# A change to a kernel

A Trainium2 kernel in Tile. Each change is traced through the code before it is run; then its result is given, and at the end why.

## The inputs

From the reference program:

~~~python
D_MODEL = 1024
BATCH = 1
SEQ = 1024
DEPTH = 1
DEC_BATCH = 8
DEC_SEQ = 1
PAST_LEN = 8192
PAGE_SIZE = 128
CONF_CH = D_MODEL // 2
CONF_KW = 31
N_HEADS = 4
HEAD_K = 128
HEAD_V = 128
QK_DIM = N_HEADS * HEAD_K
V_DIM = N_HEADS * HEAD_V
QKV_DIM = 2 * QK_DIM + V_DIM
SHORT_KW = 4
CHUNK = 64
D_FF = -(-(8 * D_MODEL) // (3 * 256)) * 256
RMS_EPS = 1e-6
LN_EPS = 1e-5
O_GLU_A = CONF_CH
O_GLU_B = 2 * CONF_CH
O_QKV = O_GLU_B + QKV_DIM
O_Z = O_QKV + V_DIM
O_BETA = O_Z + N_HEADS
O_ALPHA = O_BETA + N_HEADS
O_MERGE_A = O_ALPHA + D_MODEL
IN_DIM = O_MERGE_A + D_MODEL
kernel_name = "hybrid_conformer_gdn_adaln_step"
_first_inputs = setup_inputs
_narrow_inputs = setup_inputs
~~~

The reference program's inputs, by name, type and shape:

~~~text
x_prompt: float32 [1, 1024, 1024]
x_sample: float32 [8, 1, 1024]
c_prompt: float32 [1, 1024]
c_sample: float32 [8, 1024]
state_conformer_conv: float32 [1, 8, 30, 512]
state_short_conv: float32 [1, 8, 3, 1536]
state_delta: float32 [1, 8, 4, 128, 128]
w_ada: float32 [1, 1024, 6144]
b_ada: float32 [1, 6144]
norm1_g: float32 [1, 1024]
w_in: float32 [1, 1024, 5128]
conf_dw_w: float32 [1, 31, 512]
conf_dw_b: float32 [1, 512]
conf_ln_g: float32 [1, 512]
conf_ln_b: float32 [1, 512]
w_conf_out: float32 [1, 512, 1024]
short_conv_w: float32 [1, 4, 1536]
a_log: float32 [1, 4]
dt_bias: float32 [1, 4]
delta_norm_g: float32 [1, 128]
w_delta_out: float32 [1, 512, 1024]
w_merge_out: float32 [1, 1024, 1024]
norm2_g: float32 [1, 1024]
w_ffn_in: float32 [1, 1024, 5632]
w_ffn_out: float32 [1, 2816, 1024]
final_norm_g: float32 [1024]
~~~

## The kernel

This version passes the check below. Parts that the changes do not touch are left out, as marked.

~~~python
from contextlib import ExitStack
import numpy as np
import concourse.bass as bass
import concourse.tile as tile
from concourse import mybir
from concourse._compat import with_exitstack
from concourse.masks import make_identity
F32 = mybir.dt.float32
F32R = mybir.dt.float32r
AF = mybir.ActivationFunctionType
ALU = mybir.AluOpType
AX = mybir.AxisListType
PSUM = bass.MemoryType.PSUM
DRAM = bass.MemoryType.DRAM
P = 128
NP = 1024
NS = 8
T = NP + NS
NCH = T // 3
KD = 8
NH = 4
NCK = 8
KW = 31
SW = 4
NF = 22
RMS_EPS = 1e-6
LN_EPS = 1e-5
FGROUPS = (7, 7, 7, 1)
AHEAD = 3
_PAR = [("g1", 8), ("g2", 8), ("gf", 8), ("bada", 48), ("cdw", 4 * KW), ("cdb", 4),
        ("clg", 4), ("clb", 4), ("scw", 12 * SW), ("dng", 1), ("alog", 4), ("dtb", 4)]
POFF = {}
_o = 0
for _n, _w in _PAR:
    POFF[_n] = (_o, _w)
    _o += _w
NPAR = _o
GLU_A, GLU_B, QT0, KT0, VT0, ZT0, MA0, MB0 = 0, 4, 8, 12, 16, 20, 24, 32
HEAD_ORDER = [KT0 + 1, QT0 + 1, KT0 + 2, QT0 + 2, GLU_B, GLU_A, KT0 + 3, QT0 + 3]
MID_ORDER = [VT0, VT0 + 1, GLU_B + 1, GLU_A + 1, VT0 + 2, VT0 + 3]
TAIL_ORDER = [GLU_B + 2, GLU_A + 2, GLU_B + 3, GLU_A + 3]
ORDER = HEAD_ORDER + MID_ORDER + TAIL_ORDER
CONV = "VPVP"
CRATE = (2, 2, 1, 2)
@with_exitstack
def trunk_step(ctx, tc, I, O):
    nc = tc.nc
    V, A, G, PE, SP = nc.vector, nc.scalar, nc.gpsimd, nc.tensor, nc.sync
    cst = ctx.enter_context(tc.tile_pool(name="cst", bufs=1))
    hp = ctx.enter_context(tc.tile_pool(name="hp", bufs=16))
    dp = ctx.enter_context(tc.tile_pool(name="dp", bufs=12))
    fp = ctx.enter_context(tc.tile_pool(name="fp", bufs=6))
    up = ctx.enter_context(tc.tile_pool(name="up", bufs=2))
    lp = ctx.enter_context(tc.tile_pool(name="lp", bufs=2))
    qp = ctx.enter_context(tc.tile_pool(name="qp", bufs=1))
    wp = ctx.enter_context(tc.tile_pool(name="wp", bufs=2))
    tp = ctx.enter_context(tc.tile_pool(name="tp", bufs=5))
    cp = ctx.enter_context(tc.tile_pool(name="cp", bufs=3))
    sm = ctx.enter_context(tc.tile_pool(name="sm", bufs=2))
    pp = ctx.enter_context(tc.tile_pool(name="pp", bufs=3, space=PSUM))
    pg = ctx.enter_context(tc.tile_pool(name="pg", bufs=4, space=PSUM))
    pk = ctx.enter_context(tc.tile_pool(name="pk", bufs=1, space=PSUM))
    dr = ctx.enter_context(tc.tile_pool(name="dr", bufs=1, space=DRAM))
    def slot_h(name, dt=F32):
        return hp.tile([P, T], dt, tag="h", name=name)
    def slot_d(name, dt=F32):
        return dp.tile([P, T], dt, tag="d", name=name)
    def slot_f(name, dt=F32):
        return fp.tile([P, T], dt, tag="f", name=name)
    def slot_u(name, dt=F32):
        return up.tile([P, NP + KW - 1], dt, tag="u", name=name)
    def slot_l(name, dt=F32):
        return lp.tile([P, T], dt, tag="l", name=name)
    def half(name):
        return tp.tile([P, 512], F32, tag="t", name=name)
    def chunk(name):
        return cp.tile([P, NCH], F32, tag="c", name=name)
    def bank_m(name):
        return pp.tile([P, 512], F32, tag="ps", name=name)
    def bank(name):
        return pg.tile([P, 512], F32, tag="pg", name=name)
    def bank_k(name):
        return pk.tile([P, 512], F32, tag="pk", name=name)
    cT = cst.tile([P, KD, 32], F32, name="cT")
    SP.dma_start(cT, I["cT"])
    x = [slot_d(f"x{k}") for k in range(KD)]
    for k in range(KD):
        SP.dma_start(x[k], I["x"][:, k, :])
    par = cst.tile([P, NPAR], F32, name="par")
    SP.dma_start(par, I["par"])
    wba = slot_u("wba")[:, :KD * 32].rearrange("p (k e) -> p k e", k=KD)
    SP.dma_start(wba, I["wba"])
    ident = cst.tile([P, P], F32, name="ident")
    make_identity(nc, ident)
    ones = cst.tile([P, 32], F32, name="ones")
    V.memset(ones, 1.0)
    sel = cst.tile([P, P], F32, name="sel")
    V.memset(sel, 0.0)
    for g in range(4):
        V.memset(sel[32 * g:32 * g + 1, :], 1.0)
    eps6 = cst.tile([P, 1], F32, name="eps6")
    V.memset(eps6, RMS_EPS)
    eps5 = cst.tile([P, 1], F32, name="eps5")
    V.memset(eps5, LN_EPS)
    A.activation(cT, cT, AF.Silu)
    def pr(name, i, n=1):
        o = POFF[name][0]
        return par[:, o + i:o + i + n]
    mods = cst.tile([P, 6, KD, 9], F32, name="mods")
    SH1, SC1, GT1, SH2, SC2, GT2 = range(6)
    along = []
    def add(gen, rate):
        along.append([gen, 0.0, rate])
    def run(gen):
        for _ in gen:
            pass
        for w in along[:]:
            if w[0] is gen:
                along.remove(w)
    def tick():
        for w in along[:]:
            w[1] += w[2]
            while w[1] >= 1:
                w[1] -= 1
                if next(w[0], along) is along:
                    along.remove(w)
                    break
    def split(dst_hi, dst_lo, src, eng):
        A.activation(dst_hi, src, AF.Copy)
        eng.tensor_tensor(dst_lo, src, dst_hi.bitcast(F32), ALU.subtract)
    win = I["win"]
# ... lines 132 to 151 left out
    class Weights:
        def __init__(self):
            self.loaded, self.ready, self.at = [], [], 0
        def load(self):
            if self.at < len(order) and not self.loaded:
                src, n = order[self.at]
                self.at += 1
                raw = wp.tile([P, 1024], F32, tag="raw", name="raw", bufs=1)
                SP.dma_start(raw[:, :n], src)
                self.loaded.append((raw, n))
        def prepare(self):
            if self.loaded and not self.ready:
                raw, n = self.loaded.pop()
                hi = wp.tile([P, 1024], F32R, tag="hi", name="whi")
                lo = wp.tile([P, 1024], F32R, tag="lo", name="wlo")
                split(hi[:, :n], lo[:, :n], raw[:, :n], G)
                self.ready.append((hi, lo))
                self.load()
        def get(self):
            if not self.ready:
                self.load()
                self.prepare()
            return self.ready.pop()
    W = Weights()
    def passes(w, xs, k, off):
        hi, lo = w
        s = slice(off + k * P, off + k * P + P)
        return ((hi[:, s], xs[k][0]), (hi[:, s], xs[k][1]), (lo[:, s], xs[k][0]))
    def part(ps, w, xs, ks, n, first, last, off=0):
        c = slice(n * NCH, (n + 1) * NCH)
        for k in ks:
            for i, (l, r) in enumerate(passes(w, xs, k, off)):
                PE.matmul(ps[:, :NCH], l, r[:, c], start=k == first and i == 0, stop=k == last and i == 2)
    def product(w, xs, nk, n, off=0, ahead=True):
        ps = bank_m("mm")
        part(ps, w, xs, range(nk), n, 0, nk - 1, off)
        return ps
    def after():
        W.prepare()
        tick()
    def tokens(n):
        return (NS, 0) if n == 0 else (0, n * NCH - NS)
    def rows_sum(srcs, c0, c1):
        w4 = (c1 - c0) // 4
        ps = bank("rs")
        for i, s in enumerate(srcs):
            for g in range(4):
                PE.matmul(ps[32 * g:32 * g + 32, :w4], ones, s[:, c0 + g * w4:c0 + (g + 1) * w4],
                          start=i == 0, stop=i == len(srcs) - 1)
        return ps, w4
    def rows_bcast(dst, rows, c0, w4):
        for g in range(4):
            ps = bank("rb")
            PE.matmul(ps[:, :w4], sel[32 * g:32 * g + 32, :], rows[32 * g:32 * g + 32, :w4],
                      start=True, stop=True)
            A.activation(dst[:, c0 + g * w4:c0 + (g + 1) * w4], ps[:, :w4], AF.Copy)
    def rstd_rows(ps, w4, n, eps):
        r = half("rr")
        A.activation(r[:, :w4], ps[:, :w4], AF.Sqrt, scale=1.0 / n, bias=eps)
        V.reciprocal(r[:, :w4], r[:, :w4])
        return r
    def rstd(dst, srcs, c0, c1, n, eps):
        ps, w4 = rows_sum(srcs, c0, c1)
        rows_bcast(dst, rstd_rows(ps, w4, n, eps), c0, w4)
    def ada_out(ps, n, dsts):
        rw = half("adr")
        A.activation(rw[:, :n], ps[:, :n], AF.Copy)
        for j in range(n // P):
            pt = bank_k("adt")
            PE.transpose(pt[:, :P], rw[:, j * P:(j + 1) * P], ident)
            for g in range(4):
                mod, kt = dsts[g][j]
                V.tensor_scalar(mods[:, mod, kt, :], pt[:, 32 * g:32 * g + 9],
                                pr("bada", mod * KD + kt), None, ALU.add)
    def modulate(xk, r, a_, sh, hi, lo, tmp, c0, c1, small, eng):
        p0 = max(c0, NS)
        V.scalar_tensor_tensor(tmp[:, p0:c1], xk[:, p0:c1], a_[:, 0:1], r[:, p0:c1], ALU.mult, ALU.mult)
        if c0 == 0:
            s = slice(0, NS)
            small.tensor_tensor(tmp[:, s], xk[:, s], r[:, s], ALU.mult)
            small.tensor_tensor(tmp[:, s], tmp[:, s], a_[:, 1:9], ALU.mult)
            small.tensor_tensor(tmp[:, s], tmp[:, s], sh[:, 1:9], ALU.add)
        A.activation(tmp[:, p0:c1], tmp[:, p0:c1], AF.Identity, bias=sh[:, 0:1])
        split(hi[:, c0:c1], lo[:, c0:c1], tmp[:, c0:c1], eng)
# ... lines 236 to 245 left out
    a1 = cst.tile([P, KD, 9], F32, name="a1")
# ... lines 247 to 249 left out
        ps = bank("ada")
# ... lines 251 to 289 left out
    beta = cst.tile([P, NH, 9], F32, name="beta")
    gg = cst.tile([P, 32], F32, name="gg")
    bg = cst.tile([P, NH, 2], F32, name="bg")
    gct, glast, egc, negc, kde, egl = (cst.tile([P, 32], F32, name=n_)
                                       for n_ in ("gct", "glast", "egc", "negc", "kde", "egl"))
    gcd = dr.tile([32, P], F32, name="gcd")
    def gates():
        bar = half("bar")
        A.activation(bar[:, NS:NS + 256], first["ba"][:, NS:NS + 256], AF.Copy)
        A.activation(bar[:32, :NS], first["ba"][:32, :NS], AF.Copy)
        yield
        gt = half("gates")
        bat = gt[:, P + 216:P + 288].rearrange("p (e c) -> p e c", c=9)
        V.memset(bat, 0.0)
        bps = bank("bat")
        for f in range(2):
            PE.transpose(bps[:, f * P:(f + 1) * P], bar[:, NS + f * P:NS + (f + 1) * P], ident)
        PE.transpose(bps[:NS, 256:288], bar[:32, :NS], ident[:32, :32])
        for f in range(2):
            V.tensor_copy(bat[:, :, f:8:2],
# ... lines 310 to 312 left out
        V.memset(triu, 1.0)
        G.affine_select(triu, triu, [[1, P]], ALU.is_ge, 0.0, base=0, channel_multiplier=-1)
        ax, eg_, den, z_, z2_, ser = (gt[:, P + 36 * i:P + 36 * i + 36].rearrange("p (h c) -> p h c", h=NH)
                                      for i in range(6))
        A.activation(beta, bat[:, 0:4, :], AF.Sigmoid)
        V.tensor_tensor(ax, bat[:, 4:8, :], pr("dtb", 0, 4).unsqueeze(2).to_broadcast([P, NH, 9]), ALU.add)
        V.tensor_scalar(eg_, ax, -1.0, None, ALU.mult)
        V.tensor_tensor(eg_, eg_, ax, ALU.min)
        A.activation(eg_, eg_, AF.Exp)
        nea = sm.tile([P, NH], F32, tag="nea", name="nea", bufs=1)
        A.activation(nea, pr("alog", 0, 4), AF.Exp)
        yield
        V.tensor_scalar(den, eg_, 2.0, None, ALU.add)
        V.reciprocal(den, den)
        V.tensor_tensor(z_, eg_, den, ALU.mult)
        V.tensor_tensor(z2_, z_, z_, ALU.mult)
        V.tensor_scalar(ser, z2_, 2.0 / 17, 2.0 / 15, ALU.mult, ALU.add)
        for d in (13, 11, 9, 7, 5, 3, 1):
            V.tensor_tensor(ser, ser, z2_, ALU.mult)
            V.tensor_scalar(ser, ser, 2.0 / d, None, ALU.add)
        V.tensor_tensor(ser, ser, z_, ALU.mult)
        V.scalar_tensor_tensor(ser, ax, 0.0, ser, ALU.max, ALU.add)
        V.tensor_scalar(nea, nea, -1.0, None, ALU.mult)
        V.tensor_tensor(gg.rearrange("p (h c) -> p h c", h=NH), ser[:, :, 0:8],
                        nea.unsqueeze(2).to_broadcast([P, NH, 8]), ALU.mult)
        V.tensor_copy(bg[:, :, 0], beta[:, :, 8])
        V.tensor_tensor(bg[:, :, 1], ser[:, :, 8], nea, ALU.mult)
        yield
        gps = bank("gc")
        PE.matmul(gps[:32, :P], gg, triu, start=True, stop=True)
        gch = half("gcT")
        gcT = gch[:32, :P]
        V.tensor_copy(gcT, gps[:32, :P])
        SP.dma_start(gcd, gcT)
        yield
        gps2 = bank("gct")
        PE.transpose(gps2[:, :32], gcT, ident[:32, :32])
        V.tensor_copy(gct, gps2[:, :32])
        SP.dma_start(glast, gcd[:, P - 1:P].rearrange("c o -> o c").partition_broadcast(P))
        A.activation(egc, gct, AF.Exp)
        V.tensor_scalar(negc, egc, -1.0, None, ALU.mult)
        yield
        V.tensor_tensor(kde, glast, gct, ALU.subtract)
        A.activation(kde, kde, AF.Exp)
        A.activation(egl, glast, AF.Exp)
    xs4 = cst.tile([P, 12, NS, SW], F32, name="xs4")
    SP.dma_start(xs4[:, :, :, 0:3], I["sshort"])
    nsp = cst.tile([P, 12, 3], F32, name="nsp")
    qkv = {}
    def qkv_chunk(R, i, n, ps):
        o, t0 = tokens(n)
        A.activation(R[:, 3 + t0:3 + t0 + NCH - o], ps[:, o:NCH], AF.Copy)
        if n == 0:
            V.tensor_copy(xs4[:, i, :, 3], ps[:, :NS])
    def qkv_done(R, mt):
        i = mt - QT0
        V.tensor_copy(nsp[:, i, :], R[:, NP:NP + 3])
        acc = (slot_d if mt < VT0 else slot_f)("cv")
        V.tensor_scalar(acc[:, :NP], R[:, 0:NP], pr("scw", i * SW), None, ALU.mult)
        for t in range(1, SW):
            V.scalar_tensor_tensor(acc[:, :NP], R[:, t:t + NP], pr("scw", i * SW + t), acc[:, :NP],
                                   ALU.mult, ALU.add)
        A.activation(acc[:, :NP], acc[:, :NP], AF.Silu)
        qkv[mt] = acc
    def raw_tile():
        R = slot_f("R")
        V.memset(R[:, 0:3], 0.0)
        return R
    def qkv_tile(mt):
        w = W.get()
        R = raw_tile()
        for n in range(3):
            qkv_chunk(R, mt - QT0, n, product(w, hs, KD, n))
            after()
        qkv_done(R, mt)
    sk, rq, rqe, wj = (cst.tile([P, 32], F32, name=n_) for n_ in ("sk", "rq", "rqe", "wj"))
    ss = cst.tile([P, NH, 2, 8], F32, name="ss")
    pd = dr.tile([P, NCK, 3, NH * P], F32, name="pd")
    md, xd, ud = (dr.tile([4, NH, NCK, 32, 32], F32, name=n_) for n_ in ("md", "xd", "ud"))
    kT, MT = {}, {}
    def diag(t_, r, cols, base=0):
        return t_[r, base:base + NP].rearrange("p (c i) -> p c i", c=NCK)[:, :, cols]
    def blk(t_, c4):
        return t_[:, c4:c4 + 4].unsqueeze(2).to_broadcast([P, 4, P])
    def c4v(ap):
        return ap.rearrange("p (c e) -> p c e", c=4)
    def prep(h):
        kh, qh = qkv[KT0 + h], qkv[QT0 + h]
        kT[h] = kh
        nps = bank("ns")
        for i, s in enumerate((kh, qh)):
            t_ = slot_f("nsq")
            A.activation(t_[:, :NP], s[:, :NP], AF.Square)
            for g in range(4):
                PE.matmul(nps[32 * g:32 * g + 32, i * 256:(i + 1) * 256], ones, t_[:, g * 256:(g + 1) * 256],
                          start=True, stop=True)
        SP.dma_start(pd[:, :, 0, h * P:(h + 1) * P], qh[:, :NP].rearrange("p (c e) -> p c e", c=NCK))
        rw = half("nr")
        A.activation(rw, nps, AF.Copy)
        yield
        ntp = bank("nt")
        for i in range(4):
            PE.transpose(ntp[:, i * P:(i + 1) * P], rw[:, i * P:(i + 1) * P], ident)
        V.tensor_copy(ss[:, h].rearrange("p i (g f) -> p i f g", f=2),
                      ntp.rearrange("p (i f g e) -> p i f g e", i=2, f=2, g=4)[:, :, :, :, 0])
        hc = slice(8 * h, 8 * h + 8)
        A.activation(sk[:, hc], ss[:, h, 0, :], AF.Sqrt, bias=eps6)
        A.activation(rq[:, hc], ss[:, h, 1, :], AF.Sqrt, bias=eps6)
        V.reciprocal(rq[:, hc], rq[:, hc])
        V.tensor_scalar(rq[:, hc], rq[:, hc], float(P) ** -0.5, None, ALU.mult)
        V.tensor_tensor(rqe[:, hc], rq[:, hc], egc[:, hc], ALU.mult)
        V.tensor_scalar(wj[:, hc], ss[:, h, 0, :], RMS_EPS, None, ALU.add)
        V.reciprocal(wj[:, hc], wj[:, hc])
        V.tensor_tensor(wj[:, hc], wj[:, hc], beta[:, h, 0:8], ALU.mult)
        Mh = slot_d(f"M{h}")
        MT[h] = Mh
        yield
        for hf in range(2):
            c0 = 8 * h + 4 * hf
            em = half("em")
            SP.dma_start(em, gcd[c0:c0 + 4, :].rearrange("c t -> (c t)").partition_broadcast(P))
            V.tensor_tensor(c4v(em), c4v(em), blk(gct, c0), ALU.subtract)
            G.affine_select(c4v(em), c4v(em), [[0, 4], [1, P]], ALU.is_ge, -1.0e4, base=0,
                            channel_multiplier=-1)
            A.activation(em, em, AF.Exp)
            mp, qps = bank("mp"), bank("qp")
            for c in range(4):
                cs = slice((4 * hf + c) * P, (4 * hf + c + 1) * P)
                b_ = slice(c * P, (c + 1) * P)
                PE.matmul(mp[:, b_], kh[:, cs], kh[:, cs], start=True, stop=True)
                PE.matmul(qps[:, b_], kh[:, cs], qh[:, cs], start=True, stop=True)
            pt_ = half("pt")
            V.tensor_tensor(pt_, qps, em, ALU.mult)
            SP.dma_start(pd[:, 4 * hf:4 * hf + 4, 1, h * P:(h + 1) * P], c4v(pt_))
            for c in range(4):
                cs = slice(NS + (4 * hf + c) * P, NS + (4 * hf + c + 1) * P)
                b_ = slice(c * P, (c + 1) * P)
                V.scalar_tensor_tensor(Mh[:, cs], mp[:, b_], wj[:, c0 + c:c0 + c + 1], em[:, b_],
                                       ALU.mult, ALU.mult)
            yield
        for a in range(4):
            r = slice(32 * a, 32 * a + 32)
            SP.dma_start(md[a, h].rearrange("c p i -> p c i"), diag(Mh, r, r, NS))
    def prep_v(h):
        vh = qkv[VT0 + h]
        for hf in range(2):
            c0 = 8 * h + 4 * hf
            vp = bank("vp")
            for c in range(4):
                cs = slice((4 * hf + c) * P, (4 * hf + c + 1) * P)
                PE.transpose(vp[:, c * P:(c + 1) * P], vh[:, cs], ident)
            for c in range(4):
                cs = slice((4 * hf + c) * P, (4 * hf + c + 1) * P)
                A.activation(vh[:, cs], vp[:, c * P:(c + 1) * P], AF.Copy, scale=sk[:, c0 + c:c0 + c + 1])
            yield
        SP.dma_start(pd[:, :, 2, h * P:(h + 1) * P], vh[:, :NP].rearrange("p (c e) -> p c e", c=NCK))
    us = slot_f("us")[:, :4 * NS * KW].rearrange("p (m b t) -> p m b t", m=4, b=NS)
    SP.dma_start(us[:, :, :, 0:KW - 1], I["sconf"])
    ca, sgm = {}, {}
    def glu_gate(m):
        w = W.get()
        sgm[m] = [chunk("sgm") for _ in range(3)]
        for n in range(3):
            ps = product(w, hs, KD, n)
            A.activation(sgm[m][n], ps[:, :NCH], AF.Sigmoid)
            after()
    def glu_value(m):
        w = W.get()
        u = slot_u("u")
        for n in range(3):
            ps = product(w, hs, KD, n)
            o, t0 = tokens(n)
            V.tensor_tensor(u[:, t0:t0 + NCH - o], ps[:, o:NCH], sgm[m][n][:, o:], ALU.mult)
            if n == 0:
                V.tensor_tensor(us[:, m, :, KW - 1], ps[:, :NS], sgm[m][n][:, :NS], ALU.mult)
            after()
        SP.dma_start(O["ncp"][:, m, :], u[:, NP - 30:NP])
        ca[m] = slot_f("ca")
        return long_conv(m, u, ca[m])
    def long_conv(m, u, acc):
        def w(d):
            return pr("cdw", m * KW + KW - 1 - d)
        if CONV[m] == "V":
            V.tensor_scalar(acc[:, NS:T], u[:, 0:NP], w(0), pr("cdb", m), ALU.mult, ALU.add)
            yield
            for d in range(1, KW):
                V.scalar_tensor_tensor(acc[:, NS + d:T], u[:, 0:NP - d], w(d), acc[:, NS + d:T], ALU.mult, ALU.add)
                yield
        else:
            A.activation(acc[:, NS:T], u[:, 0:NP], AF.Identity, scale=w(0), bias=pr("cdb", m))
            yield
            t_ = slot_f("ct")
            for d in range(1, KW):
                for b in (512, d):
                    e = NP if b == 512 else 512
                    A.activation(t_[:, b:e], u[:, b - d:e - d], AF.Copy, scale=w(d))
                    G.tensor_tensor(acc[:, NS + b:NS + e], acc[:, NS + b:NS + e], t_[:, b:e], ALU.add)
                    yield
        t_ = half("cs")
        t3 = t_[:, :NS * KW].rearrange("p (b t) -> p b t", b=NS)
        V.tensor_tensor(t3, us[:, m], pr("cdw", m * KW, KW).unsqueeze(1).to_broadcast([P, NS, KW]), ALU.mult)
        V.tensor_reduce(acc[:, 0:NS], t3, AX.X, ALU.add)
        V.tensor_scalar(acc[:, 0:NS], acc[:, 0:NS], pr("cdb", m), None, ALU.add)
    R0 = raw_tile()
    for n in range(3):
        qkv_chunk(R0, KT0 - QT0, n, first["k"][n])
    Rq = raw_tile()
    for n in range(2):
        qkv_chunk(Rq, 0, n, first["q"][n])
    qkv_chunk(Rq, 0, 2, product(first["w2"], hs, KD, 2))
    qkv_done(R0, KT0)
    qkv_done(Rq, QT0)
    convs = {}
    def tile_of(t):
        if t >= VT0:
            qkv_tile(t)
            works[t] = prep_v(t - VT0)
            add(works[t], 1)
        elif t >= QT0:
            qkv_tile(t)
            if t == KT0 + 1:
                add(prep(0), 1)
            if t < KT0:
                works[t] = prep(t - QT0)
                add(works[t], 1)
        elif t >= GLU_B:
            glu_gate(t - GLU_B)
        else:
            m = t - GLU_A
            convs[m] = glu_value(m)
            add(convs[m], CRATE[m])
    works = {}
    add(gates(), 2)
    for t in HEAD_ORDER:
        tile_of(t)
    run(works[QT0 + 3])
    D, X, Tm = slot_d("D"), slot_d("X"), slot_d("Xt")
    SP.dma_start(D[:, :1024], md.rearrange("a h c p i -> (a h c) (p i)"))
    V.memset(X[:, :1024], 0.0)
    X3 = X[:, :1024].rearrange("p (i e) -> p i e", i=32)
    D3 = D[:, :1024].rearrange("p (j i) -> p j i", j=32)
    V.memset(X[:, 0:1024:33], 1.0)
    T3 = Tm[:, :1024].rearrange("p (i e) -> p i e", i=32)
    for j in range(31):
        n = 31 - j
        V.tensor_tensor(T3[:, :n, :j + 1], D3[:, j, j + 1:].unsqueeze(2).to_broadcast([P, n, j + 1]),
                        X3[:, j, :j + 1].unsqueeze(1).to_broadcast([P, n, j + 1]), ALU.mult)
        V.tensor_tensor(X3[:, j + 1:, :j + 1], X3[:, j + 1:, :j + 1], T3[:, :n, :j + 1], ALU.subtract)
    V.tensor_copy(T3, X3.rearrange("p i e -> p e i"))
    TT = []
    for h in range(NH):
        t_ = slot_d(f"TT{h}")
        V.memset(t_[:, :NP], 0.0)
        TT.append(t_)
    flat = "a h c p i -> (a h c) (p i)"
    SP.dma_start(xd.rearrange(flat), X[:, :1024])
    SP.dma_start(ud.rearrange(flat), Tm[:, :1024])
    for h in range(NH):
        for a in range(4):
            r = slice(32 * a, 32 * a + 32)
            SP.dma_start(diag(MT[h], r, r, NS), xd[a, h].rearrange("c p i -> p c i"))
            SP.dma_start(diag(TT[h], r, r), ud[a, h].rearrange("c p i -> p c i"))
    for t in MID_ORDER:
        tile_of(t)
    run(works[VT0 + 3])
    def cm(t_, r, cols, c):
        return t_[r, NS + c * P + cols.start:NS + c * P + cols.stop]
    def ct(t_, r, cols, c):
        return t_[r, c * P + cols.start:c * P + cols.stop]
    def c8v(ap):
        return ap.rearrange("p (c i) -> p c i", c=NCK)
    def b8(t_, r, h, n):
        return t_[r, (h % (512 // (8 * n))) * 8 * n:(h % (512 // (8 * n)) + 1) * 8 * n]
    def mm8(ps, r, h, n, lhsT, rhs):
        for c in range(NCK):
            PE.matmul(b8(ps, r, h, n)[:, c * n:(c + 1) * n], lhsT(c), rhs(c), start=True, stop=True)
    def rr(b):
        return slice(64 * b, 64 * b + 32), slice(64 * b + 32, 64 * b + 64)
    w32 = [(bank("w32"), half("W32")) for _ in range(2)]
    for hp2 in range(2):
        wps, Wt = w32[hp2]
# ... lines 594 to 597 left out
        for b in range(2):
            r1 = rr(b)[1]
            A.activation(Wt[r1, :], wps[r1, :], AF.Copy)
    for hp2 in range(2):
        wps, Wt = w32[hp2]
        zps = bank("z32")
        for h in (2 * hp2, 2 * hp2 + 1):
            for b in range(2):
                r0, r1 = rr(b)
                wb = b8(Wt, r1, h, 32)
                mm8(zps, r0, h, 32, lambda c: wb[:, c * 32:c * 32 + 32], lambda c: ct(TT[h], r1, r1, c))
                if b == 0:
                    mm8(zps, r1, h, 32, lambda c: ct(TT[h], r1, r1, c), lambda c: wb[:, c * 32:c * 32 + 32])
        for h in (2 * hp2, 2 * hp2 + 1):
            for b in range(2):
                r0, r1 = rr(b)
                A.activation(diag(TT[h], r0, r1), c8v(b8(zps, r0, h, 32)), AF.Copy, scale=-1.0)
                if b == 0:
                    V.tensor_scalar(diag(MT[h], r1, r0, NS), c8v(b8(zps, r1, h, 32)), -1.0, None, ALU.mult)
                    V.memset(diag(MT[h], r0, r1, NS), 0.0)
    s0, s1 = slice(0, 64), slice(64, 128)
    w64 = []
    for h in range(NH):
        ps = bank("w64")
        Wt = half("W64")
        mm8(ps, s1, h, 64, lambda c: cm(MT[h], s0, s1, c), lambda c: cm(MT[h], s0, s0, c))
        A.activation(Wt[s1, :], ps[s1, :], AF.Copy)
        w64.append((ps, Wt))
    for h in range(NH):
        ps, Wt = w64[h]
        mm8(ps, s0, h, 64, lambda c: Wt[s1, c * 64:c * 64 + 64], lambda c: ct(TT[h], s1, s1, c))
        A.activation(diag(TT[h], s0, s1), c8v(ps[s0, :]), AF.Copy, scale=-1.0)
    S = cst.tile([P, 512], F32, name="S")
    oss = cst.tile([P, 32], F32, name="oss")
    ov = [MT[h][:, NS:T] for h in range(NH)]
    oss3 = oss.rearrange("p (h c) -> p h c", h=NH)
    def h4(ap):
        return ap.rearrange("p (h e) -> p h e", h=NH)
    def load_chunk(c):
        ld = slot_l("ld")
        SP.dma_start(ld[:, :1024], pd[:, c, 1:3, :].rearrange("p i e -> p (i e)"))
        qc = None
        if c:
            qc = qp.tile([P, 512], F32, tag="qc", name="qc")
            SP.dma_start(qc, pd[:, c, 0, :])
        return ld[:, 0:512], ld[:, 512:1024], qc
    def keys(c):
        kps = bank_k("kp")
        for h in range(NH):
            PE.transpose(kps[:, h * P:(h + 1) * P], kT[h][:, c * P:(c + 1) * P], ident)
        kd = qp.tile([P, 512], F32, tag="kd", name="kd")
        V.tensor_tensor(h4(kd), h4(kps), kde[:, c:32:8].unsqueeze(2).to_broadcast([P, NH, P]), ALU.mult)
        return kd
    nxt = load_chunk(0)
    for c in range(NCK):
        cs = slice(c * P, (c + 1) * P)
        hs4 = [slice(h * P, (h + 1) * P) for h in range(NH)]
        def col(t_, h):
            return t_[:, 8 * h + c:8 * h + c + 1]
        pc, vc, qc = nxt
        if c:
            ks, qs = bank("ks"), bank("qs")
            t1 = half("t1")
            for h, e in enumerate(hs4):
                PE.matmul(ks[:, e], kT[h][:, cs], S[:, e], start=True, stop=True)
                V.scalar_tensor_tensor(vc[:, e], ks[:, e], col(negc, h), vc[:, e], ALU.mult, ALU.add)
            for h, e in enumerate(hs4):
                PE.matmul(qs[:, e], qc[:, e], S[:, e], start=True, stop=True)
                A.activation(t1[:, e], qs[:, e], AF.Copy, scale=col(rqe, h))
        kd = keys(c)
        ty = bank("ty")
        vh = half("vh")
        for h, e in enumerate(hs4):
            PE.matmul(ty[:, e], TT[h][:, cs], vc[:, e], start=True, stop=True)
            A.activation(vh[:, e], ty[:, e], AF.Copy, scale=col(wj, h))
        ds_ = bank("ds")
        for h, e in enumerate(hs4):
            PE.matmul(ds_[:, e], kd[:, e], vh[:, e], start=True, stop=True)
            if c:
                V.scalar_tensor_tensor(S[:, e], S[:, e], col(egl, h), ds_[:, e], ALU.mult, ALU.add)
            else:
                V.tensor_copy(S[:, e], ds_[:, e])
        if c + 1 < NCK:
            nxt = load_chunk(c + 1)
        po = bank("po")
        for h, e in enumerate(hs4):
            PE.matmul(po[:, e], pc[:, e], vh[:, e], start=True, stop=True)
        for h, e in enumerate(hs4):
            if c:
                V.scalar_tensor_tensor(ov[h][:, cs], po[:, e], col(rq, h), t1[:, e], ALU.mult, ALU.add)
            else:
                V.tensor_scalar(ov[h][:, cs], po[:, e], col(rq, h), None, ALU.mult)
        osq = half("osq")
        for h, e in enumerate(hs4):
            A.activation(osq[:, e], ov[h][:, cs], AF.Square)
        V.tensor_reduce(oss3[:, :, c], h4(osq), AX.X, ALU.add)
    SP.dma_start(O["ndp"], S)
    SP.dma_start(O["nsp"], nsp)
    for t in TAIL_ORDER:
        tile_of(t)
    SP.dma_start(O["ncs"], us[:, :, :, 1:KW])
    def ada_rest():
        for i, mod in enumerate((GT1, SC2, SH2, GT2)):
            ps = bank("ada")
            for k in range(KD):
                raw = wp.tile([P, 1024], F32, tag="aw", name="aw", bufs=1)
                SP.dma_start(raw, I["wada2"][i, k])
                yield
                for g in range(4):
                    PE.matmul(ps[32 * g:32 * g + 32, :256], cT[:, k, :], raw[:, g * 256:(g + 1) * 256],
                              start=k == 0, stop=k == KD - 1)
            ada_out(ps, 256, [[(mod, 2 * g), (mod, 2 * g + 1)] for g in range(4)])
    oTs = cst.tile([P, NH, NS], F32, name="oTs")
    def sample():
        SP.dma_start(O["nss"], xs4[:, :, :, 1:4])
        sch = half("sc")
        sc = sch[:, :12 * NS * SW].rearrange("p (m b t) -> p m b t", m=12, b=NS)
        scw = pr("scw", 0, 12 * SW).rearrange("p (m t) -> p m t", t=SW).unsqueeze(2)
        for m in range(12):
            V.tensor_tensor(sc[:, m], xs4[:, m], scw[:, m].to_broadcast([P, NS, SW]), ALU.mult)
        ys = sm.tile([P, 12, NS], F32, tag="ys", name="ys", bufs=1)
        V.tensor_reduce(ys, sc, AX.X, ALU.add)
        A.activation(ys, ys, AF.Silu)
        srow = sm.tile([P, 8], F32, tag="srow", name="srow", bufs=1)
        V.memset(srow, 0.0)
        for h in range(NH):
            SP.dma_start(srow[32 * h:32 * h + 8, 0:2], bg[:8, h, :])
        yield
        pads = half("pads")
        V.memset(pads, 0.0)
        pad3 = pads.rearrange("p (i r) -> p i r", r=32)
        V.tensor_copy(pad3[:, 0:12, :NS], ys)
        yield
        pkt = bank("pkt")
        for i, src in enumerate((4, 0, 8)):
            for h in range(NH):
                PE.matmul(pkt[32 * h:32 * h + 32, i * P:(i + 1) * P], pad3[:, src + h, :], ident,
                          start=True, stop=True)
        smr = slot_l("smr")
        kr, vn, egs, scr, qr, vr, os_, dg = (smr[:, i * P:(i + 1) * P] for i in range(8))
        V.tensor_copy(kr, pkt[:, 0:P])
        V.tensor_copy(qr, pkt[:, P:2 * P])
        V.tensor_copy(vr, pkt[:, 2 * P:3 * P])
        yield
        skq = bank("skq")
        for h in range(NH):
            kq = half("kq")
            V.memset(kq, 0.0)
            V.tensor_copy(kq[:, 0:232:33], ys[:, 4 + h, :])
            V.tensor_copy(kq[:, 256:488:33], ys[:, h, :])
            kq4 = kq.rearrange("p (i b r) -> p i b r", i=2, b=NS)
            st = slot_l("sd")
            SP.dma_start(st[:, :1024], I["sdelta"][:, h, :])
            yield
            for i in range(2):
                for b in range(NS):
# ... lines 754 to 761 left out
        rk2 = sm.tile([P, 2], F32, tag="rk2", name="rk2", bufs=1)
        A.activation(rk2, srow[:, 2:4], AF.Sqrt, bias=eps6)
        V.reciprocal(rk2, rk2)
        V.tensor_scalar(rk2[:, 1:2], rk2[:, 1:2], float(P) ** -0.5, None, ALU.mult)
        sg = sm.tile([P, 4], F32, tag="sg", name="sg", bufs=1)
        A.activation(sg[:, 0:1], srow[:, 1:2], AF.Exp)
        yield
        V.scalar_tensor_tensor(sg[:, 1:2], sg[:, 0:1], -1.0, rk2[:, 0:1], ALU.mult, ALU.mult)
        V.scalar_tensor_tensor(vn, skq[:, 0:P], sg[:, 1:2], vr, ALU.mult, ALU.add)
        V.tensor_scalar(vn, vn, srow[:, 0:1], None, ALU.mult)
        V.tensor_tensor(sg[:, 2:3], srow[:, 4:5], rk2[:, 0:1], ALU.mult)
        V.tensor_tensor(sg[:, 2:3], sg[:, 2:3], rk2[:, 1:2], ALU.mult)
        V.tensor_tensor(sg[:, 3:4], sg[:, 0:1], rk2[:, 1:2], ALU.mult)
        V.tensor_scalar(os_, vn, sg[:, 2:3], None, ALU.mult)
        V.scalar_tensor_tensor(os_, skq[:, P:2 * P], sg[:, 3:4], os_, ALU.mult, ALU.add)
        V.tensor_tensor(scr, os_, os_, ALU.mult)
        sos = sm.tile([P, 1], F32, tag="sos", name="sos", bufs=1)
        V.tensor_reduce(sos, scr, AX.X, ALU.add)
        A.activation(sos, sos, AF.Sqrt, scale=1.0 / P, bias=eps6)
        V.reciprocal(sos, sos)
        V.tensor_scalar(os_, os_, sos[:, 0:1], None, ALU.mult)
        yield
        ops = bank("ops")
        PE.transpose(ops[:, :P], os_, ident)
        V.tensor_copy(oTs, ops[:, :P].rearrange("p (h r) -> p h r", h=NH)[:, :, :NS])
        V.tensor_scalar(kr, kr, rk2[:, 0:1], None, ALU.mult)
        V.tensor_scalar(dg, ident, sg[:, 0:1], None, ALU.mult)
        V.memset(scr, 1.0)
        hot = sm.tile([P, NS], F32, tag="hot", name="hot", bufs=1)
# ... lines 791 to 813 left out
        ps, w4 = rows_sum(cc, 0, T)
# ... lines 815 to 820 left out
        ps = bank("rs")
# ... lines 822 to 847 left out
        t_ = slot_d("ta")
# ... lines 849 to 857 left out
    ro = cst.tile([P, 32], F32, name="ro")
    A.activation(ro, oss, AF.Sqrt, scale=1.0 / P, bias=eps6)
# ... lines 860 to 863 left out
        for hf in range(2):
# ... lines 865 to 893 left out
        hi, lo = sl("oh", F32R), sl("ol", F32R)
# ... lines 895 to 897 left out
    def merge_gate(m):
        w = W.get()
        sbs[m] = slot_f("sb")
        for n in range(3):
            ps = product(w, hs, KD, n)
            A.activation(sbs[m][:, n * NCH:(n + 1) * NCH], ps[:, :NCH], AF.Sigmoid)
            after()
    def second(m, w):
        for n in range(3):
            ps = product(w, os2, 4, n, off=(m % 2) * 512)
            c = slice(n * NCH, (n + 1) * NCH)
            V.tensor_tensor(sbs[m][:, c], sbs[m][:, c], ps[:, :NCH], ALU.mult)
            V.tensor_tensor(ta[m][:, c], ta[m][:, c], sbs[m][:, c], ALU.add)
            if n == 1:
                after()
    def merged(m):
        hi, lo = slot_h("mh", F32R), slot_h("ml", F32R)
        for n in range(3):
            c = slice(n * NCH, (n + 1) * NCH)
            split(hi[:, c], lo[:, c], ta[m][:, c], V)
        ms.append((hi, lo))
# ... lines 919 to 931 left out
    def residual(xk, ps, gate, n):
        o, _ = tokens(n)
        a, b = n * NCH + o, (n + 1) * NCH
        V.scalar_tensor_tensor(xk[:, a:b], ps[:, o:NCH], gate[:, 0:1], xk[:, a:b], ALU.mult, ALU.add)
        if n == 0:
            t_ = sm.tile([P, NS], F32, tag="rs8", name="rs8")
            V.tensor_tensor(t_, ps[:, :NS], gate[:, 1:9], ALU.mult)
            V.tensor_tensor(xk[:, :NS], xk[:, :NS], t_, ALU.add)
# ... lines 940 to 957 left out
        hi, lo = slot_h("h2h", F32R), slot_h("h2l", F32R)
# ... lines 959 to 1000 left out
_OUTS = {"y": (P, KD, T), "ncp": (P, 4, 30), "ncs": (P, 4, NS, 30), "nsp": (P, 12, 3), "nss": (P, 12, NS, 3),
         "ndp": (P, NH * P), "nds": (P, NH, NS * P)}
def _layout(i):
    def f(a):
        return np.asarray(a)
    def cols(v, n):
        return f(v).reshape(n, P).T
    def tiles(w, mt=P):
        w = f(w)
        k, n = w.shape
        return np.ascontiguousarray(
            w.reshape(k // P, P, n // mt, mt).transpose(2, 1, 0, 3).reshape(n // mt, P, (k // P) * mt))
# ... lines 1013 to 1053 left out
def kernel(**inputs):
# ... lines 1055 to 1058 left out
    arrays, I, O = {}, {}, {}
    for n, a in _layout(inputs).items():
        arrays[f"in_{n}_dram"] = a
        I[n] = nc.dram_tensor(f"in_{n}_dram", a.shape, mybir.dt.from_np(a.dtype), kind="ExternalInput").ap()
    for n, s in _OUTS.items():
        O[n] = nc.dram_tensor(f"out_{n}_dram", s, F32, kind="ExternalOutput").ap()
# ... lines 1065 to 1080 left out
~~~

## The check

Each version is built for the chip and then run in the instruction-level simulator with its race detector on. The run must end, and the outputs must be finite and agree with the reference within bounds. A version can fail by a data race, a semaphore race, a deadlock, NaN or inf, wrong values, a read of memory that it has not written, or a refusal by the build. The simulator fills memory that was never written with NaN and refuses most reads of bytes that still belong to an earlier tile. Tile gives a tile its slot at its first write; tiles of one tag take their slots in the order in which the code first writes them, while other ready work may be reordered; a deadlock over slots is found when the kernel is built.

## Change 1, to the kernel above

~~~diff
--- before.py
+++ after.py
@@ -36,12 +36,12 @@
     _o += _w
 NPAR = _o
 GLU_A, GLU_B, QT0, KT0, VT0, ZT0, MA0, MB0 = 0, 4, 8, 12, 16, 20, 24, 32
-HEAD_ORDER = [KT0 + 1, QT0 + 1, KT0 + 2, QT0 + 2, GLU_B, GLU_A, KT0 + 3, QT0 + 3]
-MID_ORDER = [VT0, VT0 + 1, GLU_B + 1, GLU_A + 1, VT0 + 2, VT0 + 3]
-TAIL_ORDER = [GLU_B + 2, GLU_A + 2, GLU_B + 3, GLU_A + 3]
+HEAD_ORDER = [KT0 + 1, QT0 + 1, KT0 + 2, QT0 + 2, KT0 + 3]
+MID_ORDER = [QT0 + 3] + [VT0 + h for h in range(NH)]
+TAIL_ORDER = [t for m in range(4) for t in (GLU_B + m, GLU_A + m)]
 ORDER = HEAD_ORDER + MID_ORDER + TAIL_ORDER
 CONV = "VPVP"
-CRATE = (2, 2, 1, 2)
+CRATE = (1, 2, 1, 2)
 @with_exitstack
 def trunk_step(ctx, tc, I, O):
     nc = tc.nc
@@ -368,10 +368,18 @@
         i = mt - QT0
         V.tensor_copy(nsp[:, i, :], R[:, NP:NP + 3])
         acc = (slot_d if mt < VT0 else slot_f)("cv")
-        V.tensor_scalar(acc[:, :NP], R[:, 0:NP], pr("scw", i * SW), None, ALU.mult)
-        for t in range(1, SW):
-            V.scalar_tensor_tensor(acc[:, :NP], R[:, t:t + NP], pr("scw", i * SW + t), acc[:, :NP],
-                                   ALU.mult, ALU.add)
+        if mt not in MID_ORDER:
+            V.tensor_scalar(acc[:, :NP], R[:, 0:NP], pr("scw", i * SW), None, ALU.mult)
+            for t in range(1, SW):
+                V.scalar_tensor_tensor(acc[:, :NP], R[:, t:t + NP], pr("scw", i * SW + t), acc[:, :NP],
+                                       ALU.mult, ALU.add)
+        else:
+            t_ = slot_l("ct")
+            A.activation(acc[:, :NP], R[:, 0:NP], AF.Copy, scale=pr("scw", i * SW))
+            for t in range(1, SW):
+                for b in (0, 512):
+                    A.activation(t_[:, b:b + 512], R[:, t + b:t + b + 512], AF.Copy, scale=pr("scw", i * SW + t))
+                    G.tensor_tensor(acc[:, b:b + 512], acc[:, b:b + 512], t_[:, b:b + 512], ALU.add)
         A.activation(acc[:, :NP], acc[:, :NP], AF.Silu)
         qkv[mt] = acc
     def raw_tile():
@@ -396,63 +404,74 @@
         return t_[:, c4:c4 + 4].unsqueeze(2).to_broadcast([P, 4, P])
     def c4v(ap):
         return ap.rearrange("p (c e) -> p c e", c=4)
-    def prep(h):
-        kh, qh = qkv[KT0 + h], qkv[QT0 + h]
+    def norms(h, i, s):
+        nps = bank("ns")
+        t_ = slot_f("nsq")
+        A.activation(t_[:, :NP], s[:, :NP], AF.Square)
+        for g in range(4):
+            PE.matmul(nps[32 * g:32 * g + 32, :256], ones, t_[:, g * 256:(g + 1) * 256], start=True, stop=True)
+        rw = half("nr")
+        A.activation(rw[:, :256], nps[:, :256], AF.Copy)
+        yield
+        ntp = bank("nt")
+        for f in range(2):
+            PE.transpose(ntp[:, f * P:(f + 1) * P], rw[:, f * P:(f + 1) * P], ident)
+        V.tensor_copy(ss[:, h, i].rearrange("p (g f) -> p f g", f=2),
+                      ntp[:, :256].rearrange("p (f g e) -> p f g e", f=2, g=4)[:, :, :, 0])
+    ems = {}
+    def prep_k(h):
+        kh = qkv[KT0 + h]
         kT[h] = kh
-        nps = bank("ns")
-        for i, s in enumerate((kh, qh)):
-            t_ = slot_f("nsq")
-            A.activation(t_[:, :NP], s[:, :NP], AF.Square)
-            for g in range(4):
-                PE.matmul(nps[32 * g:32 * g + 32, i * 256:(i + 1) * 256], ones, t_[:, g * 256:(g + 1) * 256],
-                          start=True, stop=True)
-        SP.dma_start(pd[:, :, 0, h * P:(h + 1) * P], qh[:, :NP].rearrange("p (c e) -> p c e", c=NCK))
-        rw = half("nr")
-        A.activation(rw, nps, AF.Copy)
-        yield
-        ntp = bank("nt")
-        for i in range(4):
-            PE.transpose(ntp[:, i * P:(i + 1) * P], rw[:, i * P:(i + 1) * P], ident)
-        V.tensor_copy(ss[:, h].rearrange("p i (g f) -> p i f g", f=2),
-                      ntp.rearrange("p (i f g e) -> p i f g e", i=2, f=2, g=4)[:, :, :, :, 0])
         hc = slice(8 * h, 8 * h + 8)
-        A.activation(sk[:, hc], ss[:, h, 0, :], AF.Sqrt, bias=eps6)
-        A.activation(rq[:, hc], ss[:, h, 1, :], AF.Sqrt, bias=eps6)
-        V.reciprocal(rq[:, hc], rq[:, hc])
-        V.tensor_scalar(rq[:, hc], rq[:, hc], float(P) ** -0.5, None, ALU.mult)
-        V.tensor_tensor(rqe[:, hc], rq[:, hc], egc[:, hc], ALU.mult)
+        em = wp.tile([P, 1024], F32, tag="aw", name="em", bufs=1)
+        ems[h] = [em[:, 0:512], em[:, 512:1024]]
+        ems["dma"] = SP.dma_start(em, gcd[8 * h:8 * h + 8, :].rearrange("c t -> (c t)").partition_broadcast(P))
+        for hf in range(2):
+            e = c4v(ems[h][hf])
+            V.tensor_tensor(e, e, blk(gct, 8 * h + 4 * hf), ALU.subtract)
+            G.affine_select(e, e, [[0, 4], [1, P]], ALU.is_ge, -1.0e4, base=0, channel_multiplier=-1)
+            A.activation(ems[h][hf], ems[h][hf], AF.Exp)
+        yield from norms(h, 0, kh)
         V.tensor_scalar(wj[:, hc], ss[:, h, 0, :], RMS_EPS, None, ALU.add)
         V.reciprocal(wj[:, hc], wj[:, hc])
         V.tensor_tensor(wj[:, hc], wj[:, hc], beta[:, h, 0:8], ALU.mult)
+        A.activation(sk[:, hc], ss[:, h, 0, :], AF.Sqrt, bias=eps6)
         Mh = slot_d(f"M{h}")
         MT[h] = Mh
         yield
         for hf in range(2):
-            c0 = 8 * h + 4 * hf
-            em = half("em")
-            SP.dma_start(em, gcd[c0:c0 + 4, :].rearrange("c t -> (c t)").partition_broadcast(P))
-            V.tensor_tensor(c4v(em), c4v(em), blk(gct, c0), ALU.subtract)
-            G.affine_select(c4v(em), c4v(em), [[0, 4], [1, P]], ALU.is_ge, -1.0e4, base=0,
-                            channel_multiplier=-1)
-            A.activation(em, em, AF.Exp)
-            mp, qps = bank("mp"), bank("qp")
+            mp = bank("mp")
             for c in range(4):
                 cs = slice((4 * hf + c) * P, (4 * hf + c + 1) * P)
-                b_ = slice(c * P, (c + 1) * P)
-                PE.matmul(mp[:, b_], kh[:, cs], kh[:, cs], start=True, stop=True)
-                PE.matmul(qps[:, b_], kh[:, cs], qh[:, cs], start=True, stop=True)
-            pt_ = half("pt")
-            V.tensor_tensor(pt_, qps, em, ALU.mult)
-            SP.dma_start(pd[:, 4 * hf:4 * hf + 4, 1, h * P:(h + 1) * P], c4v(pt_))
+                PE.matmul(mp[:, c * P:(c + 1) * P], kh[:, cs], kh[:, cs], start=True, stop=True)
             for c in range(4):
                 cs = slice(NS + (4 * hf + c) * P, NS + (4 * hf + c + 1) * P)
                 b_ = slice(c * P, (c + 1) * P)
-                V.scalar_tensor_tensor(Mh[:, cs], mp[:, b_], wj[:, c0 + c:c0 + c + 1], em[:, b_],
+                c0 = 8 * h + 4 * hf + c
+                V.scalar_tensor_tensor(Mh[:, cs], mp[:, b_], wj[:, c0:c0 + 1], ems[h][hf][:, b_],
                                        ALU.mult, ALU.mult)
             yield
         for a in range(4):
             r = slice(32 * a, 32 * a + 32)
             SP.dma_start(md[a, h].rearrange("c p i -> p c i"), diag(Mh, r, r, NS))
+    def prep_q(h):
+        kh, qh = qkv[KT0 + h], qkv[QT0 + h]
+        hc = slice(8 * h, 8 * h + 8)
+        SP.dma_start(pd[:, :, 0, h * P:(h + 1) * P], qh[:, :NP].rearrange("p (c e) -> p c e", c=NCK))
+        for hf in range(2):
+            qps = bank("qp")
+            for c in range(4):
+                cs = slice((4 * hf + c) * P, (4 * hf + c + 1) * P)
+                PE.matmul(qps[:, c * P:(c + 1) * P], kh[:, cs], qh[:, cs], start=True, stop=True)
+            pt_ = ems[h][hf]
+            V.tensor_tensor(pt_, qps, pt_, ALU.mult)
+            SP.dma_start(pd[:, 4 * hf:4 * hf + 4, 1, h * P:(h + 1) * P], c4v(pt_))
+            yield
+        yield from norms(h, 1, qh)
+        A.activation(rq[:, hc], ss[:, h, 1, :], AF.Sqrt, bias=eps6)
+        V.reciprocal(rq[:, hc], rq[:, hc])
+        V.tensor_scalar(rq[:, hc], rq[:, hc], float(P) ** -0.5, None, ALU.mult)
+        V.tensor_tensor(rqe[:, hc], rq[:, hc], egc[:, hc], ALU.mult)
     def prep_v(h):
         vh = qkv[VT0 + h]
         for hf in range(2):
@@ -478,7 +497,7 @@
             after()
     def glu_value(m):
         w = W.get()
-        u = slot_u("u")
+        u = (slot_u, slot_u, slot_u, slot_f)[m]("u")
         for n in range(3):
             ps = product(w, hs, KD, n)
             o, t0 = tokens(n)
@@ -501,12 +520,12 @@
         else:
             A.activation(acc[:, NS:T], u[:, 0:NP], AF.Identity, scale=w(0), bias=pr("cdb", m))
             yield
-            t_ = slot_f("ct")
             for d in range(1, KW):
                 for b in (512, d):
                     e = NP if b == 512 else 512
-                    A.activation(t_[:, b:e], u[:, b - d:e - d], AF.Copy, scale=w(d))
-                    G.tensor_tensor(acc[:, NS + b:NS + e], acc[:, NS + b:NS + e], t_[:, b:e], ALU.add)
+                    t_ = half("ct")[:, :e - b]
+                    A.activation(t_, u[:, b - d:e - d], AF.Copy, scale=w(d))
+                    G.tensor_tensor(acc[:, NS + b:NS + e], acc[:, NS + b:NS + e], t_, ALU.add)
                     yield
         t_ = half("cs")
         t3 = t_[:, :NS * KW].rearrange("p (b t) -> p b t", b=NS)
@@ -524,17 +543,11 @@
     qkv_done(Rq, QT0)
     convs = {}
     def tile_of(t):
-        if t >= VT0:
+        if t >= QT0:
             qkv_tile(t)
-            works[t] = prep_v(t - VT0)
-            add(works[t], 1)
-        elif t >= QT0:
-            qkv_tile(t)
-            if t == KT0 + 1:
-                add(prep(0), 1)
-            if t < KT0:
-                works[t] = prep(t - QT0)
-                add(works[t], 1)
+            g = prep_v(t - VT0) if t >= VT0 else prep_k(t - KT0) if t >= KT0 else prep_q(t - QT0)
+            works[t] = g
+            add(g, 1)
         elif t >= GLU_B:
             glu_gate(t - GLU_B)
         else:
@@ -542,10 +555,16 @@
             convs[m] = glu_value(m)
             add(convs[m], CRATE[m])
     works = {}
-    add(gates(), 2)
+    g = gates()
+    for _ in range(5):
+        next(g)
+    run(g)
+    for f, mt in ((prep_k, KT0), (prep_q, QT0)):
+        works[mt] = f(0)
+        add(works[mt], 1)
     for t in HEAD_ORDER:
         tile_of(t)
-    run(works[QT0 + 3])
+    run(works[KT0 + 3])
     D, X, Tm = slot_d("D"), slot_d("X"), slot_d("Xt")
     SP.dma_start(D[:, :1024], md.rearrange("a h c p i -> (a h c) (p i)"))
     V.memset(X[:, :1024], 0.0)
@@ -574,7 +593,8 @@
             SP.dma_start(diag(TT[h], r, r), ud[a, h].rearrange("c p i -> p c i"))
     for t in MID_ORDER:
         tile_of(t)
-    run(works[VT0 + 3])
+    for t in works:
+        run(works[t])
     def cm(t_, r, cols, c):
         return t_[r, NS + c * P + cols.start:NS + c * P + cols.stop]
     def ct(t_, r, cols, c):
@@ -701,7 +721,8 @@
             ps = bank("ada")
             for k in range(KD):
                 raw = wp.tile([P, 1024], F32, tag="aw", name="aw", bufs=1)
-                SP.dma_start(raw, I["wada2"][i, k])
+                with tc.issue_after(ems["dma"].ins):
+                    SP.dma_start(raw, I["wada2"][i, k])
                 yield
                 for g in range(4):
                     PE.matmul(ps[32 * g:32 * g + 32, :256], cT[:, k, :], raw[:, g * 256:(g + 1) * 256],
~~~

### Trace

1. Hunks in order.
- Orders: GLU tiles all move to `TAIL_ORDER`; `QT0 + 3` moves to `MID_ORDER`; `CRATE[0]` becomes 1.
- `qkv_done`: MID tiles use ScalarE plus GpSimd with scratch `slot_l("ct")` (tag `l`, 2 slots).
- `prep` splits into `norms`, `prep_k`, `prep_q`; `em` becomes one [128,1024] tile of tag `aw` (`bufs=1`), written in `prep_k`, reused in `prep_q`; PSUM tag `pg` (4 banks).
- `glu_value`: `u` of m=3 comes from tag `f`.
- `long_conv`: scratch becomes `half("ct")` (tag `t`, 5 slots).
- `tile_of` adds one generator per q, k, v tile.
- `gates()` is driven by five `next(g)`, then `run(g)`; `prep_k(0)` and `prep_q(0)` are added together; `run(works[KT0 + 3])`.
- All `works` are run after MID.
- `ada_rest`: `tc.issue_after(ems["dma"].ins)` around the `aw` load.

2. Does `next(g)` run past the end of `gates()`? The printed yields follow `bar`, `nea`, `bg`, the `gcd` DMA and `negc`: five. Five calls stop at the fifth yield; `run(g)` emits `kde`, `egl`. No StopIteration, and `gct`, `egc`, `beta`, `gcd` are written before any prep step. Lines 310 to 312 are left out.

3. Steps of each generator. `prep_k(h)`: k1 (em DMA, subtract, select, Exp, first half of `norms`), k2 (transposes, `wj`, `sk`), k3 and k4 (`Mh` for hf 0 and 1, reading `ems[h][hf]`), k5 (`md` DMAs). `prep_q(h)`: q1 and q2 (`V.tensor_tensor(pt_, qps, pt_, ALU.mult)` with `pt_ = ems[h][hf]`, in place), q3, q4 (norms, `rq`). So q1 replaces the decay `em[:, 0:512]` with `qps * em`; q2 does the same for the upper half. `Mh` needs the plain decay: k3 must be traced before q1, k4 before q2.

4. Trace order for head 0. `along = [prep_k(0), prep_q(0)]`, both rate 1. `qkv_tile` calls `after()` three times, each a `tick()` that gives one `next` per entry in list order.
- Tile KT0+1, tick 1: k0.1 creates `ems[0]`, so q0.1 finds the key. q0.1 then overwrites `ems[0][0]`.
- Tick 2: k0.2, q0.2 overwrites `ems[0][1]`.
- Tick 3: k0.3 executes `V.scalar_tensor_tensor(Mh[:, cs], mp[:, b_], wj[...], ems[h][hf][:, b_], ...)` with hf=0. It reads bytes q0.1 already rewrote. Then q0.3.
- Tile QT0+1, tick 4: k0.4 reads `ems[0][1]`, rewritten by q0.2; q0.4 ends; k1.1.

Does a left-out line tick between the two adds? The loop `for f, mt in ((prep_k, KT0), (prep_q, QT0))` is printed whole and has no tick; `tile_of` follows at once. Tile orders the k0.3 read after the q0.1 write as a read-after-write dependency, so nothing races. `M0 = (k·k) * wj * (k·q) * em` instead of `(k·k) * wj * em`, in all eight chunks of head 0.

5. Heads 1 to 3, same test. `prep_k(1)` is added after tile KT0+1: k1.1 to k1.3 at ticks 4 to 6, k1.4 at tick 7. `prep_q(1)` is added after tile QT0+1: q1.1 at tick 7, q1.2 at tick 8. k1.3 (6) precedes q1.1 (7); k1.4 (7) precedes q1.2 (8). Head 2: k2.1 to k2.4 at ticks 10 to 13, q2.1 at 13, q2.2 at 14: correct. Head 3: `run(works[KT0 + 3])` emits all five steps before QT0+3. Only head 0 is damaged.

6. What does the damaged `M0` give? The diagonal blocks go to `md`, into `D`, and the 31-step elimination builds `TT[0]`; off-diagonal blocks feed w32 and w64. Each entry is the true one (beta times a normalised k·k times decay) multiplied by the raw dot product k·q of un-normalised SiLU outputs over 128 channels. That factor is of modest size and either sign. The masked side stays zero: `exp(-1e4)` times a finite number. The inverse may grow geometrically along a 128 chunk, damped by the decay; overflow of fp32 needs growth near 1e38, compounded over chunks through `S` and squared in `osq`. That is possible but depends on input scales that cannot be derived here. Head 0 of `ndp` and the `y` path differ from the reference in any case.

7. Can the single `aw` slot deadlock? em(h+1) needs em(h) released. Last readers of em0: k0.4, traced at tick 4 just before k1.1 in list order. em1: q1.2's `pd` DMA at tick 8, before k2.1 at tick 10. em2: q2.2 at tick 14, before the k3 run after tick 15. em3: q3.1 and q3.2 at the first ticks of tile VT0, far before `ada_rest`. Every release is traced ahead of the next first write. `issue_after` names em3's DMA on the same SP queue and only points backwards; left-out `ada_first` may use the tag earlier and cannot be checked.

8. Tag `d`, 12 slots. After tick 15: K0 to K3 and M0 to M2 are seven, Q0 to Q2 are released after their norms (q2.3 at tick 15). M3 makes eight, `D, X, Tm` eleven. TT0 takes the twelfth; TT1 takes `D`'s slot after the loop; TT2 and TT3 wait for the `xd`/`ud` DMAs, which read only `X` and `Tm`, traced later but dependent on nothing that waits. That is K×4, M×4, TT×4 = 12, and Q3's `slot_d("cv")` is the thirteenth. Is there a free slot? K tiles live to the scan, M and TT too. Q3's `acc` is first written in MID, after the TT memsets in code order, and tiles of one tag are first written in code order. Every one of the twelve has a reader that depends on Q3: K tiles and TT tiles are read in every scan chunk, whose `pc` and `qc` load `pd` columns of head 3 written by `prep_q(3)`; M tiles are written as `ov` there.

9. Check of step 8: does each holder really depend on Q3? `kT[h]` is last read by `keys(7)` and `ks` at c=7. `ks` needs `S` from chunk 6, which needs `vc` from `ld`. `load_chunk` reads `pd[:, c, 1:3, :]`, including `pd[:, c, 1, 384:512]`, written by q3.1 and q3.2 from `qps`, which reads Q3's tile. `TT[h]` is read with `vc` likewise; `ov[h]` needs `pc`. In the passing code Q3 was finished before `D`, so twelve sufficed. Here none of these twelve holders of tag `d` frees its slot before Q3 is written, unless `x` tiles change the count, and those only add holders. The cycle is closed: Q3 waits for a slot, every slot waits for Q3.

10. Remaining places. `slot_l("ct")` is [128,1032], columns below 1024; `R[:, 3+512:3+1024]` ends at 1027. GpSimd operands are SBUF only. `half("ct")[:, :e - b]` is at most 512 wide. m=3's `u` uses columns below 1024 of 1032. `norms` reads only the 256 columns it wrote.

11. Weighing. The head-0 overwrite of `em` gives wrong values, but only at run time. The tag `d` shortage of steps 8 and 9 follows from printed lines on every schedule, and a deadlock over slots is found at build, so it should be met first.

Verdict before the run: it deadlocks (chance of passing: 3 in 100).

### Result

The version deadlocked.

~~~text
DeadlockException: Deadlock detected!
Tile aw_3919 (needed by I-3920, InstDMACopy from kernel.py::725) is waiting for a slot of tag 'aw' (without tag= or offset=, a tile's tag is its name) of pool 'wp' (bufs=1); all of that tag's slots are held by em_1517.
Tile mm_2053 (needed by I-2054, InstMatmult from kernel.py::184) is waiting for a slot of tag 'ps' of pool 'pp' (bufs=3); all of that tag's slots are held by mm_1922, mm_1972, mm_2007.
Tile kp_2714 (needed by I-2715, InstMatmult from kernel.py::667) is waiting for a slot of tag 'pk' of pool 'pk' (bufs=1); all of that tag's slots are held by kp_2650.
Tile kd_2655 (needed by I-2656, InstTensorTensor from kernel.py::669) is waiting for a slot of tag 'kd' (without tag= or offset=, a tile's tag is its name) of pool 'qp' (bufs=1); all of that tag's slots are held by kd_2591.
Tile raw_2207 (needed by I-2208, InstDMACopy from kernel.py::160) is waiting for a slot of tag 'raw' (without tag= or offset=, a tile's tag is its name) of pool 'wp' (bufs=1); all of that tag's slots are held by raw_2084.
Tile whi_2203 (needed by I-2205, InstActivation from kernel.py::129) is waiting for a slot of tag 'hi' of pool 'wp' (bufs=2); all of that tag's slots are held by whi_1949, whi_2080.
Tile cv_1776 (needed by I-1778, InstActivation from kernel.py::378) is waiting for a slot of tag 'd' of pool 'dp' (bufs=12); all of that tag's slots are held by M0_901, M1_1071, M2_1343, M3_1546, TT0_1638, TT1_1640, TT2_1642, TT3_1644, cv_1239, cv_1511, cv_724, cv_954.
If the tiles on a line above must be live at the same time, raise bufs= for their tag or give some of them another tag.
  line 1086, in kernel: with _tile.TileContext(nc, schedule_with_timeline_sim=True) as tc:
~~~

## Trying a fix

Steps 8 and 9 found it: `cv_1776` is Q3's `acc`; the twelve holders of tag `d` are K0 to K3 (four `cv`), M0 to M3 and TT0 to TT3. `aw_3919` waits for `em_1517`, which Q3 releases. Step 4's overwrite of `ems[0]` needs mending too.

~~~diff
--- before.py
+++ after.py
@@ -368,5 +368,5 @@
         i = mt - QT0
         V.tensor_copy(nsp[:, i, :], R[:, NP:NP + 3])
-        acc = (slot_d if mt < VT0 else slot_f)("cv")
+        acc = (slot_f if mt in MID_ORDER else slot_d)("cv")
         if mt not in MID_ORDER:
             V.tensor_scalar(acc[:, :NP], R[:, 0:NP], pr("scw", i * SW), None, ALU.mult)
@@ -562,5 +562,5 @@
     for f, mt in ((prep_k, KT0), (prep_q, QT0)):
         works[mt] = f(0)
-        add(works[mt], 1)
+        add(works[mt], 3 if f is prep_k else 1)
     for t in HEAD_ORDER:
         tile_of(t)
~~~

Q3 leaves tag `d` at twelve. Tag `f` then holds at most `us`, Q3, `R`, `nsq` and V0 in trace order, five of six. At rate 3, k0.3 precedes q0.1 and k0.4 precedes q0.2, while q0.2 still precedes em1. The remaining risk is the tail, where `us`, four `ca` and the last `u` fill tag `f`, beside left-out users. A pass is more likely than not. Chance of passing: 77 in 100.

The patched version passed the check.

The pass confirms that tag `d` suffices once Q3's `acc` lies in tag `f`, and that the tail fits too; the patched version was not run on a chip. The patch cures the fault. The rate of 3 by recount mends the overwrite of `ems[0]`, but no run tested that hunk alone. It gives up some interleaving of `prep_k(0)` with the tiles after it; Q3 stays in `MID_ORDER`.

## Why change 1 failed

By the stated rule of the check, tiles of one tag are first written in code order. By the message, a tile waits until its tag has a free slot. A cycle closes when every holder's last use depends on the waiting tile. In the kernel before the change Q3 stood in `HEAD_ORDER`, and `run(works[QT0 + 3])` finished its readers before `D` was written.

The second fault, found in the trace, has its own rule: a buffer rewritten in place keeps its old value only for readers traced before the rewrite. Before the change `pt_` was a tile of its own, so `em` stayed plain.

On a chip. The build stops while the instructions are being ordered, so no program exists and nothing reaches a chip.

On a chip. The build stops while the instructions are being ordered, so no program exists and nothing reaches a chip.

The trace in hindsight. Steps 8 and 9 decided it, and both hold. The result settles step 9's doubt about the `x` tiles: none is among the holders. The wait of tag `aw` fits step 7, since em3's last readers are in `prep_q(3)`, stalled behind Q3.

The overwrite of steps 4 and 6 never ran, because the build stopped first; the patched version orders `Mh` ahead of it. Step 6's size of the error was a guess, and steps 2 and 7 touched left-out lines.

To carry over. When a change moves a tile's production later, past other allocations of the same tag, count that tag's live tiles at its new first write against `bufs`, and check whether each holder has a use that depends on the moved tile, directly or through another wait.
